# A change to a kernel

A Trainium2 kernel in raw Bass. Each change is traced through the code before it is run; then its result is given, and at the end why.

## The inputs

From the reference program:

~~~python
D_MODEL = 1024
BATCH = 1
SEQ = 512
DEPTH = 2
N_A_LAYERS = DEPTH // 2
N_B_LAYERS = DEPTH - N_A_LAYERS
HEAD_DIM = 128
GDN_HEADS = 6
GDN_WIDTH = GDN_HEADS * HEAD_DIM
CONV_WIDTH = 4
CHUNK = 64
FOX_HEADS = 6
FOX_WIDTH = FOX_HEADS * HEAD_DIM
Q_BLOCK = 128
MEM_LEN = 256
MEM_HEADS = 4
MEM_HEAD_DIM = 64
MEM_WIDTH = MEM_HEADS * MEM_HEAD_DIM
MIX_WIDTH = GDN_WIDTH + MEM_WIDTH
A_IN_WIDTH = 4 * GDN_WIDTH + 2 * GDN_HEADS + MEM_WIDTH
B_IN_WIDTH = FOX_WIDTH + MEM_WIDTH
KV_WIDTH = 2 * FOX_WIDTH + FOX_HEADS
FFN_HIDDEN = 2816
EPS = 1e-6
NEG_INF = -1e30
kernel_name = "yoco_gdn_fox_macaron_memory"
~~~

The reference program's inputs, by name, type and shape:

~~~text
x: float32 [1, 512, 1024]
mem: float32 [1, 256, 1024]
ffn1_norm: float32 [2, 1024]
ffn1_w_gate_up: float32 [2, 1024, 5632]
ffn1_w_down: float32 [2, 2816, 1024]
mix_norm: float32 [2, 1024]
ffn2_norm: float32 [2, 1024]
ffn2_w_gate_up: float32 [2, 1024, 5632]
ffn2_w_down: float32 [2, 2816, 1024]
gdn_w_in: float32 [1, 1024, 3340]
gdn_conv: float32 [1, 4, 2304]
gdn_A_log: float32 [1, 6]
gdn_dt_bias: float32 [1, 6]
gdn_out_norm: float32 [1, 128]
fox_w_in: float32 [1, 1024, 1024]
w_out: float32 [2, 1024, 1024]
mem_norm: float32 [1024]
mem_w_kv: float32 [2, 1024, 512]
kv_norm: float32 [1024]
kv_w: float32 [1024, 1542]
kv_b_f: float32 [6]
final_norm: float32 [1024]
~~~

## The kernel

This version passes the check below. Parts that the changes do not touch are left out, as marked.

~~~python
import math
from contextlib import ExitStack
import concourse.bass as bass
from concourse import mybir
F32 = mybir.dt.float32
F32R = mybir.dt.float32r
ALU = mybir.AluOpType
ACT = mybir.ActivationFunctionType
AX_X = mybir.AxisListType.X
P = 128
D_MODEL = 1024
SEQ = 512
# ... lines 13 to 25 left out
KT = D_MODEL // P
# ... lines 27 to 39 left out
MEM_AFTER = (4, 5, 6, 7)
MEM_VALUES_AFTER = 8
HEAD_UNITS = 10
BLOCK = 32
# ... lines 44 to 49 left out
K_UNITS, Q_UNITS, V_UNITS, QM_UNIT, Z_UNITS = (1, 2, 3), (4, 5, 6), (7, 8, 9), 10, (11, 12, 13)
# ... lines 51 to 70 left out
PAIRS = KT // 2
BLOCK_W = PAIRS * P
DIRECT_W = 3 * BLOCK_W
T4, T2, T3 = 0, 1, 2
S1, S2, S4, S3 = 0, 1, 2, 3
DONE = 5
# ... lines 77 to 79 left out
LATE_T = 1
# ... lines 81 to 84 left out
def unit_plan(phases):
    first_unit, first_group, sizes = {}, {}, []
# ... lines 87 to 89 left out
        first_unit[name], first_group[name] = len(sizes), group
# ... lines 91 to 112 left out
def build_trunk(nc, mem, x, ffn1_norm, ffn1_gu, ffn1_down, mix_norm, ffn2_norm, ffn2_gu, ffn2_down,
# ... lines 114 to 116 left out
    first_unit, first_group, unit_words = unit_plan(phases)
# ... lines 118 to 129 left out
    fed_by = {"up0": "xtr0", "gdnin0": "down0", "up1": "wout0", "kv0": "down1", "up2": "kv0",
              "foxin0": "down2", "up3": "wout1"}
    with ExitStack() as ctx:
# ... lines 133 to 258 left out
        core = Region(x_at, X_BYTES)
# ... lines 260 to 346 left out
        raw_in = [sem(f"raw_in{s}") for s in range(2)]
# ... lines 348 to 367 left out
        pool_sum, dve_sum = sem("pool_sum"), sem("dve_sum")
        direct_hi, direct_lo, sums_hi, sums_lo = (sem(n) for n in (
            "direct_hi", "direct_lo", "sums_hi", "sums_lo"))
        product_done, part_taken, gate_step, half_scaled = (sem(n) for n in (
# ... lines 372 to 424 left out
        def slot(u0):
            return u0 % 2
        feeds = {feeder: name for name, feeder in fed_by.items()}
        def seven_index(name):
            return SEVEN.index(name)
        def units_before(name):
            return NP * seven_index(name) - HEAD_UNITS
        def sums_made(name):
            return units_before(name) + seven_index(name) - 1
        def whole_first(name):
            return fed_by[name] in second_half
        def pair_step(feeder, kk, step):
            done = LATE_T
# ... lines 438 to 455 left out
        def weights_landed(u0, i=0):
            return 32 * (u0 // 2 + 1) + 32 * i
        block = ctx.enter_context(nc.Block())
        @block.sync
        def _(sp):
            def load(u0, parts, i=0, summed=None):
# ... lines 462 to 465 left out
                for dst, src in parts:
                    sp.dma_start(dst, src).then_inc(raw_in[slot(u0)], 16)
# ... lines 468 to 480 left out
            for name in phases:
                kind, idx = name[:-1], int(name[-1])
                u = first_unit[name]
                if kind == "xtr":
# ... lines 485 to 497 left out
                    for gu in (0, 1):
                        sp.dma_start(first_w[:, half:, gu, :],
                                     ffn_gu[0][:, half:, gu * FFN:gu * FFN + P]).then_inc(raw_in[0], 16)
# ... lines 501 to 604 left out
        def _(pe):
# ... lines 606 to 671 left out
            def operands(name):
                def of(kk):
                    even, odd, lo_cols, hi_cols = 2 * kk, 2 * kk + 1, slice(0, TOK), slice(TOK, SEQ)
                    if name == "B11":
                        return x_hi[:, even, lo_cols], x_lo[:, even, lo_cols]
                    if name == "T1":
                        return x_hi[:, even, hi_cols], x_lo[:, even, hi_cols]
                    if name == "B21":
                        return x_hi[:, odd, lo_cols], x_lo[:, odd, lo_cols]
                    if name == "B22":
                        return x_hi[:, odd, hi_cols], x_lo[:, odd, hi_cols]
                    t = {"T4": T4, "T2": T2, "T3": T3}[name]
                    return t_x[:, t, 0, kk, :], t_x[:, t, 1, kk, :]
                return of
# ... lines 686 to 690 left out
            def direct_at(u, q):
                return lambda kk: (slot(u), (3 * kk + q) * P)
            def sum_at(u, r):
                return lambda kk: (slot(u + 1), r * BLOCK_W + kk * P)
            def seven_regions(g0):
                b = bank_of(g0)
                lo_cols, hi_cols = slice(0, TOK), slice(TOK, SEQ)
# ... lines 698 to 700 left out
            def seven_product(dst, weights, x_of):
                for kk in range(PAIRS):
                    last = seven_part(dst, weights, x_of, kk, first=True, last=True)
                return last
            def whole_unit(name, u, g):
                x, b, s = seven_index(name), bank_of(g), slot(u)
                late = second_half[fed_by[name]]
                pe.wait_ge(lo_ready, u + 1)
                bank_free(g)
                for kk in range(PAIRS):
                    pe.wait_ge(pair_ready, pair_step(fed_by[name], kk, 3))
                    for c in (2 * kk, 2 * kk + 1) if kk else (1, 0):
                        for o in range(2):
# ... lines 714 to 723 left out
                            if c == KT - 1 and o == 0:
                                last.then_inc(product_done, DONE - 2)
                        if c in (4, 5):
                            last.then_inc(product_done, 1)
                last.then_inc(unit_done, 1)
            def seven_first(name, u, g):
                x = seven_index(name)
                to = seven_regions(g)
                early_sum = lambda kk: (slot(u), DIRECT_W + kk * P)
                last_pair = PAIRS - 1
                def part(product, weights, operand, kk, first=False, last=False):
                    return seven_part(to[product], weights, operands(operand), kk, first=first, last=last)
                pe.wait_ge(direct_lo, units_before(name) + 1)
                bank_free(g)
                for kk in range(last_pair):
                    pe.wait_ge(pair_ready, pair_step(fed_by[name], kk, 2))
                    pe.wait_ge(t_ready, PAIRS * x + kk + 1)
                    part(2, direct_at(u, 2), "B21", kk, first=True)
                    part(1, direct_at(u, 0), "B11", kk, first=True)
                    if kk == 0:
                        pe.wait_ge(sums_lo, sums_made(name) + 1)
                    part(5, early_sum, "T1", kk, first=True)
                    done = part(4, direct_at(u, 1), "T4", kk)
                done.then_inc(product_done, 1)
                pe.wait_ge(sums_lo, sums_made(name) + 2)
# ... lines 749 to 755 left out
                pe.wait_ge(pair_ready, pair_step(fed_by[name], last_pair, 2))
                part(2, direct_at(u, 2), "B21", last_pair)
                part(1, direct_at(u, 0), "B11", last_pair)
                part(5, early_sum, "T1", last_pair)
                pe.wait_ge(t_ready, PAIRS * x + last_pair + 1)
                part(4, direct_at(u, 1), "T4", last_pair, last=True).then_inc(product_done, 1)
                part(3, sum_at(u, S4), "B22", last_pair, last=True).then_inc(product_done, 1)
                part(6, sum_at(u, S2), "T2", last_pair, last=True).then_inc(product_done, 2)
                part(7, sum_at(u, S3), "T3", last_pair, last=True).then_inc(unit_done, 1)
            def seven_unit(name, u, g, n, i=0, spread=False):
                x = seven_index(name)
                to = seven_regions(g + n)
                pe.wait_ge(direct_lo, units_before(name) + n + 1 + 2 * i)
# ... lines 769 to 778 stand in the diff
                seven_product(to[5], sum_at(u, S1), operands("T1")).then_inc(product_done, 1)
                seven_product(to[6], sum_at(u, S2), operands("T2")).then_inc(product_done, 1)
                pe.wait_ge(lo_ready, u + n + 1 + 2 * i)
                pe.wait_ge(part_taken, units_before(name) + n + 1 + 2 * i)
                seven_product(to[3], sum_at(u, S4), operands("B22")).then_inc(product_done, 1)
                seven_product(to[7], sum_at(u, S3), operands("T3")).then_inc(unit_done, 1)
# ... lines 785 to 828 left out
            for name in phases:
                kind, idx = name[:-1], int(name[-1])
                u, g = first_unit[name], first_group[name]
# ... lines 832 to 855 left out
                elif name == "up0":
# ... lines 857 to 864 left out
                    for n in range(HEAD_UNITS):
                        nu = first_up_unit(n)
                        if n == 0:
                            unit(u, g, x_hi, x_lo, feed=KT * feeds_before[fed_by[name]], turn=turn_x)
# ... lines 869 to 916 left out
                elif kind == "up":
                    if whole_first(name):
# ... lines 919 to 921 left out
                    seven_unit(name, u, g, 1, spread=whole_first(name))
# ... lines 923 to 925 left out
                elif name == LAST_DOWN:
# ... lines 927 to 942 left out
                    for x in range(2):
                        for n, tiles in enumerate(LAST_TILES):
# ... lines 945 to 956 left out
                            for i, tokens in enumerate(groups):
                                if x == 0 and n == 0:
                                    pe.wait_ge(evac, g - 1 + i)
                                for k_at, c in enumerate(tiles):
                                    for t in tokens:
                                        toks = slice(t * P, (t + 1) * P)
                                        cols = slice(k_at * HALF_COLS, (k_at + 1) * HALF_COLS)
# ... lines 964 to 980 left out
                elif kind == "gdnin":
                    bz, by = bank_of(g + Z_UNITS[0]), bank_of(g + QM_UNIT)
# ... lines 983 to 1200 left out
                elif name == "wout0":
                    def mix_column(n, c, first, last, outs=range(2)):
                        hi, lo = gdn_mixed(c)
                        s = slot(u + n)
                        for o in outs:
                            at = c * 2 * P + o * P
                            done = split_products(ps[:, bank_of(g + n) + o, :], w_hi[s][:, at:at + P],
                                                  w_lo[s][:, at:at + P], hi, lo, first, last)
                        if last:
                            done.then_inc(unit_done, 1)
# ... lines 1211 to 1237 left out
                elif name == "wout1":
# ... lines 1239 to 1286 left out
                    for n in (2, 3):
# ... lines 1288 to 1292 left out
                        for c in range(KT):
                            if n == 2 and c == KT // 2:
                                pe.wait_ge(lo_ready, u + n + 1)
                            for o in range(2):
                                done = column(n, c, o, first=c == 0, last=c == KT - 1)
                        done.then_inc(unit_done, 1)
                elif kind == "kv":
                    stacked_unit(u, g, KT * feeds_before[fed_by[name]])
                    for n in range(1, 1 + HEADS):
                        unit(u + n, g + n, x_hi, x_lo, release=n == HEADS,
                             beside=(lambda c: c == 0 and spread_sum(fed_by[name])) if n == 1 else None,
                             part=LEAD_PARTS[name] if n == 1 else None)
                elif kind == "foxin":
# ... lines 1306 to 1381 left out
                    unit(u, g, x_hi, x_lo, feed=KT * feeds_before[fed_by[name]])
                    spread_sum(fed_by[name])
# ... lines 1384 to 1404 left out
        def _(act):
            def round_hi_part(u, part):
                s, half = slot(u), unit_words[u] // 2
                if part == 0:
                    act.wait_ge(raw_in[s], weights_landed(u))
# ... lines 1410 to 1413 left out
            def round_hi(u, i=0):
                if not isinstance(u, int) or u < units:
                    n, s = unit_words[u], slot(u)
                    act.wait_ge(raw_in[s], weights_landed(u, i))
# ... lines 1418 to 1425 left out
            def square_free(name, c, i=0):
                done = KT * sums_before[name] + c
                if done >= 2:
                    act.wait_ge(sum_ready, done - 1 + 2 * i)
# ... lines 1430 to 1460 left out
            def even_hi(name, kk):
                act.wait_ge(t_sum_ready, 4 * (PAIRS * seven_index(feeds[name]) + kk) + 1)
                nc.scalar.activation(x_hi[:, 2 * kk, :], even_f[name][:, kk, :], ACT.Copy).then_inc(pair_hi_ready, 1)
            def t_hi(name, kk):
                act.wait_ge(t_sum_ready, 4 * (PAIRS * seven_index(feeds[name]) + kk) + 4)
                nc.scalar.activation(t_x[:, :, 0, kk, :], t_f[:, :, 1, kk, :], ACT.Copy).then_inc(t_hi_ready, 1)
            def direct_round(u, m, pairs=slice(0, PAIRS), i=0):
                return nc.scalar.activation(direct(w_hi, slot(u))[:, pairs],
                                            direct_blocks(slot(u + m))[:, pairs, 1:4, :], ACT.Copy)
# ... lines 1470 to 1475 stand in the diff
                direct_round(u, 0).then_inc(direct_hi, 1)
                act.wait_ge(pool_sum, 2 * units_before(name) + 1)
                sum_round(slot(u), S1, S2, DIRECT_W).then_inc(sums_hi, 1)
            def seven_lead_more(name, u, columns):
                act.wait_ge(dve_sum, 2 * units_before(name) + 2)
                columns()
                sum_round(slot(u + 1), S2, S3, BLOCK_W).then_inc(sums_hi, 1)
            def seven_lead_last(name, u):
                act.wait_ge(pool_sum, 2 * units_before(name) + 2)
# ... lines 1485 to 1491 left out
            for name in phases:
                kind, idx = name[:-1], int(name[-1])
                u, g = first_unit[name], first_group[name]
                gain = gain_after.get(name)
                if kind == "xtr":
                    def load_x(n):
                        cols = slice(X_COLS[n] * P, X_COLS[n + 1] * P)
# ... lines 1499 to 1512 left out
                    def round_quarter(i, signal):
                        words = slice(i * FULL_UNIT // 4, (i + 1) * FULL_UNIT // 4)
                        nc.scalar.activation(w_hi[0][:, words], raw[0][:, words], ACT.Copy).then_inc(signal, 1)
                    for c in range(KT):
# ... lines 1517 to 1524 left out
                        if c == 3:
                            act.wait_ge(raw_in[0], weights_landed(0))
# ... lines 1527 to 1538 left out
                    act.wait_ge(raw_in[1], weights_landed(1))
# ... lines 1540 to 1554 left out
                elif kind == "up":
                    before = units_before(name)
                    done = DONE * before
                    if name == "up0":
# ... lines 1559 to 1562 left out
                        for n in range(HEAD_UNITS - 1):
# ... lines 1564 to 1566 left out
                            else:
                                act.wait_ge(raw_in[slot(u + nu + 2)], weights_landed(u + nu + 2))
                                act.wait_ge(unit_done, u + nu + 1)
                                direct_round(u + nu + 2, 0).then_inc(direct_hi, 1)
# ... lines 1571 to 1591 left out
                    def take_first(n, j, i=0, closed=1):
                        act.wait_ge(product_done, done + DONE * n + closed + 2 * DONE * i)
                        nc.scalar.activation(first_taken[:, j, :], ps[:, bank_of(g + n), 0:TOK],
                                             ACT.Copy).then_inc(part_taken, 2 if n == 1 and normed else 1)
                    def silu(n, j, i=0):
                        steps = 3 if n == 0 and normed else 0
# ... lines 1598 to 1600 left out
                    def take_whole():
                        act.wait_ge(unit_done, u + 1)
                        act.wait_ge(sum_ready, KT * (sums_before[fed_by[name]] + 1))
# ... lines 1604 to 1610 left out
                    def first_sums(n, product, i=0):
                        act.wait_ge(pool_sum, 2 * (before + n) + 1 + 4 * i)
                        act.wait_ge(dve_sum, 2 * (before + n) + 1 + 4 * i)
                        if n == 1 and normed:
                            sum_round(slot(u + 1), S1, S4, 0).then_inc(sums_hi, 3)
                        else:
                            act.wait_ge(product_done, product + 2 * DONE * i)
                            sum_round(slot(u + 1), S1, S4, 0).then_inc(sums_hi, 1)
                    def split_hi(n):
                        k = tile_at(n)
                        act.wait_ge(prod_ready, NP * idx + n + 1)
                        if k == T4_TILES:
                            act.wait_ge(product_done, done + DONE * (NP - 1) + 2)
                        if k == T2_TILES:
                            act.wait_ge(product_done, done + DONE * (NP - 1) + 4)
# ... lines 1626 to 1629 left out
                        if k == TAKEN_TILES:
                            act.wait_ge(evac, g + NP)
                        nc.scalar.activation(hid_hi[:, k, :], hid[:, k, :], ACT.Copy).then_inc(hid_hi_ready, 1)
                    def next_direct(n, i=0):
# ... lines 1634 to 1640 stand in the diff
                            act.wait_ge(product_done, done + DONE * n + 2 + 2 * DONE * i)
                            direct_round(u, n + 1, i=i).then_inc(direct_hi, 1)
                    def step(n, j, i=0, split=None):
# ... lines 1644 to 1652 stand in the diff
                            silu(0, 0)
                            first_sums(3, at + 4)
                            silu(1, 1)
                            return
                        if n:
                            if n > 1:
                                silu(n - 1, 1 - j, i)
                            take_first(n, j, i)
# ... lines 1661 to 1670 stand in the diff
                        act.wait_ge(dve_sum, 2 * (before + n) + 1)
                        act.wait_ge(unit_done, u + n)
                        sum_round(slot(u + 1), S1, S4, 0).then_inc(sums_hi, 1)
                        nc.scalar.activation(x_hi[:, 0:KT:2, TOK:], even_f["xtr0"][:, :, TOK:],
# ... lines 1675 to 1679 left out
                        take_first(n, n % 2)
                        next_direct(n)
                        first_sums(n + 1, done + DONE * n + 4)
                    normed = fed_by[name] != "kv0"
# ... lines 1684 to 1704 left out
                    take_first(NP - 1, 1)
                    for n in range(FREE_TILES, FREE_TILES + PAIRS):
                        split_hi(n)
                    act.wait_ge(product_done, done + DONE * (NP - 1) + 2)
# ... lines 1709 to 1783 left out
                elif kind == "gdnin":
                    qkv = [t[:, 2 * n:2 * n + 2, :] for t in (k, q, v) for n in range(HEADS // 2)]
                    tiles = [2 * m + o for m in (*range(3, 6), *range(0, 3), *range(6, 9)) for o in range(2)]
                    by = 2 * ((g + QM_UNIT) % 2)
# ... lines 1788 to 1799 left out
                    def token_values(m):
                        act.wait_ge(v_turned, m + 1)
                        b = (4, 6, by)[m]
# ... lines 1803 to 1805 left out
                    def values_ready(m):
                        act.wait_ge(u_prod, m + 1)
                        nc.scalar.activation(two_banks(v_tok, m), ps[:, by:by + 2, :], ACT.Copy).then_inc(u_ready, 1)
                    def token_keys(m):
                        act.wait_ge(k_turned, m + 1)
                        b = (4, 6, by)[m]
# ... lines 1812 to 1816 left out
                    for n in range(11):
                        if n == 0:
                            root_mean_square(fed_by[name], rstd[:])
# ... lines 1820 to 1927 left out
                elif name == "wout0":
                    for n in range(KT // 2):
# ... lines 1930 to 1935 left out
                        act.wait_ge(evac, g + n + 1)
                        even_source(name, n)
                        odd_hi(name, n)
                        late_hi(name, n)
# ... lines 1940 to 1945 stand in the diff
                    def memory_hi(t):
                        act.wait_ge(ma_pv, MT + t + 1)
                        nc.scalar.activation(fmem_hi[:, t, :], ps[:, (b1 + 1, 4)[t], :],
                                             ACT.Copy).then_inc(mix_hi, 1)
# ... lines 1950 to 1962 left out
                    for n in range(KT // 2):
# ... lines 1964 to 1967 left out
                        act.wait_ge(evac, g + n + 1)
                        even_source(name, n)
                        odd_hi(name, n)
                        late_hi(name, n)
# ... lines 1972 to 1977 stand in the diff
                    for n in range(1 + HEADS):
                        up = u + HEADS + 1
                        if n == HEADS:
                            act.wait_ge(unit_done, up)
                            odd_hi(name, PAIRS - 1)
                            even_hi(name, PAIRS - 1)
                            seven_lead_last(feeds[name], up)
                        elif n == HEADS - 1:
                            seven_lead(feeds[name], up)
# ... lines 1987 to 1999 left out
                        if n == HEADS - 1:
# ... lines 2001 to 2004 left out
                            seven_lead_more(feeds[name], up,
                                            lambda: act.wait_ge(x_free, N_REL * releases[name] + HEADS))
                elif kind == "foxin":
                    b1 = 2 * ((g + 1) % 2)
                    root_mean_square(fed_by[name], rstd[:])
# ... lines 2010 to 2041 left out
        def _(dve):
            def cut_lo_part(u, part, hi_parts=None, part_signal=None):
# ... lines 2044 to 2048 left out
                cols = slice(part * half, (part + 1) * half)
# ... lines 2050 to 2076 left out
            def scaled(dst, g0, outs, scale, tokens=SEQ, signal=None):
                src = ps[:, bank_of(g0):bank_of(g0) + outs, 0:tokens]
                by = scale.rearrange("p (o n) -> p o n", o=1).broadcast_to([P, outs, tokens])
                nc.vector.tensor_tensor(dst, src, by, ALU.mult).then_inc(evac, 1)
            def pair_columns(name, kk):
                at = 4 * (PAIRS * seven_index(feeds[name]) + kk)
                gain = gain_after[name] + 2 * kk
                even_gain, odd_gain = gains[:, gain:gain + 1], gains[:, gain + 1:gain + 2]
                src, even, odd = even_f[name], h[:, 2 * kk, :], h[:, 2 * kk + 1, :]
                t2 = t_f[:, T2, 1, kk, :]
                def t_one():
                    dve.wait_ge(even_ready, at // 4 + 1)
                    nc.vector.scalar_tensor_tensor(src[:, kk, TOK:], even[:, TOK:], even_gain, src[:, kk, 0:TOK],
                                                   op0=ALU.mult, op1=ALU.subtract).then_inc(t_sum_ready, 1)
                def t_two():
                    dve.wait_ge(t_sum_ready, at + 1)
                    nc.vector.scalar_tensor_tensor(t2, odd[:, TOK:], odd_gain, src[:, kk, TOK:],
                                                   op0=ALU.mult, op1=ALU.subtract).then_inc(t_sum_ready, 1)
                def t_four_three():
                    dve.wait_ge(t_sum_ready, at + 2)
                    nc.vector.scalar_tensor_tensor(t_f[:, T4, 1, kk, :], odd[:, 0:TOK], odd_gain, t2,
                                                   op0=ALU.mult, op1=ALU.subtract).then_inc(t_sum_ready, 1)
                    nc.vector.tensor_tensor(t_f[:, T3, 1, kk, :], t2, src[:, kk, 0:TOK],
                                            ALU.subtract).then_inc(t_sum_ready, 1)
                def odd_lo():
                    dve.wait_ge(pair_hi_ready, pair_step(name, kk, 1))
                    nc.vector.scalar_tensor_tensor(x_lo[:, 2 * kk + 1, :], odd, odd_gain,
                                                   x_hi[:, 2 * kk + 1, :].bitcast(F32), op0=ALU.mult,
                                                   op1=ALU.subtract).then_inc(pair_ready, 1)
                def late_lo():
                    dve.wait_ge(pair_hi_ready, pair_step(name, kk, 2))
                    nc.vector.scalar_tensor_tensor(second_half[name][:, 1, kk, :], even[:, TOK:], even_gain,
                                                   second_half[name][:, 0, kk, :].bitcast(F32), op0=ALU.mult,
                                                   op1=ALU.subtract).then_inc(pair_ready, 1)
                def even_lo():
                    dve.wait_ge(pair_hi_ready, pair_step(name, kk, 3 if name in second_half else 2))
                    nc.vector.tensor_tensor(x_lo[:, 2 * kk, :], src[:, kk, :], x_hi[:, 2 * kk, :].bitcast(F32),
                                            ALU.subtract).then_inc(pair_ready, 1)
                def t_lo():
                    dve.wait_ge(t_hi_ready, at // 4 + 1)
                    nc.vector.tensor_tensor(t_x[:, :, 1, kk, :], t_f[:, :, 1, kk, :], t_x[:, :, 0, kk, :].bitcast(F32),
                                            ALU.subtract).then_inc(t_ready, 1)
                return t_one, t_two, t_four_three, odd_lo, even_lo, t_lo, late_lo
            def add_square(name, c):
                done = KT * sums_before[name] + c
                dve.wait_ge(sq_ready, done + 1)
                if c == 0:
                    dve.wait_ge(sum_zero, sums_before[name])
                else:
# ... lines 2126 to 2141 stand in the diff
                nc.vector.tensor_tensor(by_pair(sums[:, S2, :]), by_pair(sums[:, S1, :]), blocks[:, :, 1, :],
                                        ALU.subtract).then_inc(dve_sum, by)
                dve.wait_ge(dve_sum, at + 1 + 4 * i)
                nc.vector.tensor_tensor(by_pair(sums[:, S4, :]), blocks[:, :, 3, :], by_pair(sums[:, S2, :]),
                                        ALU.subtract).then_inc(dve_sum, 1)
            def direct_cut(u, m, pairs=slice(0, PAIRS)):
# ... lines 2148 to 2153 stand in the diff
                                        w_hi[s][:, cols].bitcast(F32), ALU.subtract).then_inc(signal, by)
            def seven_lead(name, u):
                dve.wait_ge(direct_hi, sums_made(name) + 1)
                direct_cut(u, 0).then_inc(direct_lo, 1)
                dve.wait_ge(sums_hi, sums_made(name) + 1)
                sum_cut(slot(u), S1, S2, DIRECT_W, sums_lo)
            def seven_lead_more(name, u):
                dve.wait_ge(sums_hi, sums_made(name) + 2)
# ... lines 2162 to 2183 left out
            for name in phases:
                kind, idx = name[:-1], int(name[-1])
                u, g = first_unit[name], first_group[name]
                gain = gain_after.get(name)
                if kind == "xtr":
# ... lines 2189 to 2191 left out
                    def cut_quarter(i, signal):
                        words = slice(i * FULL_UNIT // 4, (i + 1) * FULL_UNIT // 4)
# ... lines 2194 to 2237 left out
                elif kind == "up":
                    before = units_before(name)
                    done = DONE * before
                    normed = fed_by[name] != "kv0"
# ... lines 2242 to 2248 left out
                    if name == "up0":
# ... lines 2250 to 2257 left out
                        for n in range(HEAD_UNITS - 1):
# ... lines 2259 to 2262 left out
                            else:
                                second_sum(name, u + len(MEM_AFTER), n + 2)
                                dve.wait_ge(direct_hi, 1)
                                direct_cut(u + nu + 2, 0).then_inc(direct_lo, 1)
                            if n in MEM_AFTER:
                                t_one, t_two, t_four_three, _, _, t_lo, _ = pair_columns("xtr0", MEM_AFTER.index(n))
                                t_one()
                                t_two()
                                t_four_three()
                                t_lo()
# ... lines 2273 to 2303 left out
                    def steps_before(n):
                        return 4 * (before + n) - (1 if n == 1 and normed else 0)
                    def partial_sums(n, j, i=0):
                        b = bank_of(g + n)
                        up, gate = gate_up[:, j, 1, :], gate_up[:, j, 0, :]
                        dve.wait_ge(part_taken, before + n + 1 + 2 * i)
                        dve.wait_ge(product_done, done + DONE * n + 4 + 2 * DONE * i)
                        product_read(n, i)
                        nc.vector.tensor_tensor(two_halves(up), over_heads(first_taken[:, j, :], 2),
                                                two_halves(ps[:, b + 1, :]), ALU.add).then_inc(
                                                    gate_step, 4 if n == 1 and normed else 1)
                        dve.wait_ge(gate_step, steps_before(n) + 1 + 8 * i)
                        nc.vector.tensor_tensor(two_halves(gate), over_heads(up[:, TOK:], 2),
                                                two_halves(ps[:, b + 4, :]), ALU.add).then_inc(gate_step, 1)
                    def up_second(n, j, i=0):
                        dve.wait_ge(product_done, done + DONE * (n + 1) + 2 * DONE * i)
                        dve.wait_ge(gate_step, steps_before(n) + 2 + 8 * i)
                        nc.vector.tensor_tensor(gate_up[:, j, 1, TOK:], gate_up[:, j, 0, TOK:],
                                                ps[:, bank_of(g + n), TOK:], ALU.add).then_inc(gate_step, 1)
# ... lines 2323 to 2335 left out
                    def first_sums(n, i=0):
                        dve.wait_ge(sums_hi, sums_made(name) + n + 2 + 2 * i)
                        sum_cut(slot(u + 1), S1, S4, 0, sums_lo, by=3 if n == 1 and normed else 1)
# ... lines 2339 to 2343 left out
                    def next_direct(n, i=0):
                        if n == 0:
                            dve.wait_ge(direct_hi, sums_made(name) + 2)
                            direct_cut(u, 1, slice(0, PAIRS - 1))
# ... lines 2348 to 2361 stand in the diff
                        if n > 1 and not (n == 2 and normed):
                            gate_scale(n - 1, 1 - j, i)
# ... lines 2364 to 2370 stand in the diff
                            next_direct(0)
                        second_sum(name, u, n + 1, i)
                        if split is not None:
                            split_lo(split)
                        if n == 0:
                            dve.wait_ge(direct_hi, sums_made(name) + 3)
                            direct_cut(u, 1, slice(PAIRS - 1, PAIRS)).then_inc(direct_lo, 1)
                        else:
                            next_direct(n, i)
                        if n == 2 and normed:
                            gate_scale(1, 1)
                        if n == 1 and not normed:
# ... lines 2383 to 2386 left out
                        partial_sums(n, j, i)
                        first_sums(n + 1, i)
                        up_second(n, j, i)
                    def first_step(n):
                        plain_gates(n - 1, u + n - 1, g + n - 1)
                        first_sums(n)
# ... lines 2393 to 2397 left out
                        second_sum(name, u, n + 1)
                        next_direct(n)
                        partial_sums(n, n % 2)
                        first_sums(n + 1)
                        up_second(n, n % 2)
                    tail = NP - 1 - FREE_TILES
                    if name == "up0":
# ... lines 2405 to 2408 left out
                        with dve.Fori(0, (NP - HEAD_UNITS) // 2 - 2) as i:
                            for j in range(2):
                                step(HEAD_UNITS + 2 + j, j, i)
# ... lines 2412 to 2418 stand in the diff
                            step(n, n % 2)
                        with dve.Fori(0, (tail - 4) // 2) as i:
                            for j in range(2):
                                step(4 + j, j, i)
# ... lines 2423 to 2430 left out
                    partial_sums(NP - 1, 1)
                    for n in range(FREE_TILES + PAIRS, FREE_TILES + 2 * PAIRS - 2):
                        split_lo(n)
                    up_second(NP - 1, 1)
# ... lines 2435 to 2439 left out
                elif name == LAST_DOWN:
                    squares, norms = KT * sums_before[name], sums_before[name]
                    def half(x):
                        return slice(x * HALF_COLS, (x + 1) * HALF_COLS)
# ... lines 2444 to 2484 left out
                elif kind == "down":
                    def step(m, j, i=0):
# ... lines 2487 to 2499 left out
                        if leads:
                            cut_lo_part(u + 2 * m + 3, 0, LEAD_PARTS[feeds[name]], part_lo)
# ... lines 2502 to 2512 left out
                elif kind == "gdnin":
                    reciprocal_of_rms(fed_by[name], rstd[:])
# ... lines 2515 to 2547 left out
                    bz, by = bank_of(g + Z_UNITS[0]), bank_of(g + QM_UNIT)
# ... lines 2549 to 2585 left out
                    def keys_ready(m):
                        dve.wait_ge(w_prod, m + 1)
                        nc.vector.tensor_copy(k[:, 2 * m:2 * m + 2, :], ps[:, by:by + 2, :]).then_inc(w_ready, 1)
# ... lines 2589 to 2599 left out
                    for n in range(10):
                        dve.wait_ge(unit_done, u + n + 1)
                        b0 = bank_of(g + n)
                        if n == 0:
                            nc.vector.tensor_tensor(a_row[0:HEADS, :], ps[0:HEADS, b0, :],
                                                    rstd[0:HEADS, :], ALU.mult)
                            rows = slice(ROW_B, ROW_B + HEADS)
                            nc.vector.tensor_tensor(a_row[rows, :], ps[rows, b0, :], rstd[rows, :], ALU.mult)
                            for r0 in (0, ROW_B):
                                low_rows = slice(STACK + r0, STACK + r0 + HEADS)
# ... lines 2610 to 2664 left out
                    def odd_head(dst, m, signal):
                        dve.wait_ge(signal, m + 1)
                        b = (4, 6, by)[m] + 1
# ... lines 2668 to 2765 left out
                    def out_lo(a, b):
                        s, cols = slot(u + 15), slice(a * 2 * P, b * 2 * P)
# ... lines 2768 to 2796 left out
                elif name == "wout0":
                    for n in range(KT // 2):
# ... lines 2799 to 2808 left out
                        if n:
                            add_square(name, 2 * n - 1)
                        feed_pair(name, n)
                elif name == "wout1":
# ... lines 2813 to 2831 left out
                    for n in range(KT // 2):
# ... lines 2833 to 2843 left out
                        if n:
                            add_square(name, 2 * n - 1)
                        feed_pair(name, n)
                elif kind == "kv":
                    reciprocal_of_rms(fed_by[name], rstd[:])
                    for n in range(1 + HEADS):
                        dve.wait_ge(unit_done, u + n + 1)
                        up = u + HEADS + 1
                        if n == HEADS:
                            odd_lo, even_lo = pair_columns(name, PAIRS - 1)[3:5]
                            odd_lo()
                            even_lo()
                        if n == 0:
# ... lines 2857 to 2859 left out
                            low_rows = slice(STACK, STACK + HEADS)
# ... lines 2861 to 2878 left out
                        if 1 <= n <= PAIRS:
                            t_one, t_two, t_four_three, _, _, t_lo = pair_columns(name, n - 1)[:6]
                            t_one()
                            t_two()
                            t_four_three()
                            t_lo()
                        if n == HEADS - 1:
                            seven_lead(feeds[name], up)
                            second_sum(feeds[name], up, 0)
                            for kk in range(PAIRS - 1):
                                odd_lo, even_lo = pair_columns(name, kk)[3:5]
                                odd_lo()
                                even_lo()
                            seven_lead_more(feeds[name], up)
                        if n == HEADS:
                            seven_lead_last(up)
                elif kind == "foxin":
                    b0, b1 = bank_of(g), bank_of(g + 1)
                    reciprocal_of_rms(fed_by[name], rstd[:])
# ... lines 2898 to 2961 left out
        def _(pool):
# ... lines 2963 to 2970 left out
            def add_square(name, b, c, tokens=SEQ, i=0):
                done = KT * sums_before[name] + c
                pool.wait_ge(sq_ready, done + 1 + 2 * i)
                if done >= 1:
                    pool.wait_ge(sum_ready, done + 2 * i)
                nc.gpsimd.tensor_tensor(square_sum[:, 0:tokens], square_sum[:, 0:tokens],
                                        gate_up[:, b, 0, 0:tokens], ALU.add).then_inc(sum_ready, 1)
# ... lines 2978 to 2982 left out
            def first_sum(u, n, free, i=0, by=1):
                blocks = direct_blocks(slot(u + n))
                pool.wait_ge(raw_in[slot(u + n)], weights_landed(u + n, i))
                if free is not None:
                    pool.wait_ge(sums_lo, free + 2 * i)
                nc.gpsimd.tensor_tensor(by_pair(sums[:, S1, :]), blocks[:, :, 0, :], blocks[:, :, 2, :],
                                        ALU.add).then_inc(pool_sum, by)
# ... lines 2990 to 2995 left out
            for name in phases:
                kind, idx = name[:-1], int(name[-1])
                u = first_unit[name]
                if kind == "up":
                    before, sums_used = units_before(name), sums_made(name)
# ... lines 3001 to 3005 left out
                    def after_second(n, i=0):
                        pool.wait_ge(dve_sum, 2 * (before + n) + 2 + 4 * i)
                    def after_direct(n, i=0):
                        pool.wait_ge(direct_lo, before + n + 1 + 2 * i)
                    def step(n, j, i=0):
                        if n or fed_by[name] == "kv0":
                            first_sum(u, n + 1, sums_used + n + 2, i)
                        if n == 2:
                            product(0, 0)
                        if n > 1:
# ... lines 3016 to 3023 stand in the diff
                        for n in range(HEAD_UNITS - 1):
                            if n == HEAD_UNITS - 2:
                                pool.wait_ge(unit_done, u + n)
# ... lines 3027 to 3051 left out
                elif kind == "down" and name != LAST_DOWN:
                    clear_sum(name)
                    with pool.Fori(0, KT // 2) as i:
                        for j in range(2):
                            add_square(name, j, j, i=i)
                elif kind == "gdnin":
                    pool.wait_ge(sum_done, sums_before[fed_by[name]])
# ... lines 3059 to 3074 left out
                    def substitute(js):
                        for j in js:
                            below, done = BLOCK - 1 - j, j + 1
                            shape = [BLOCKS * SOLVES, below, done]
                            tmp = tri_tmp[0:BLOCKS * SOLVES, 0:below * done].rearrange("k (i c) -> k i c", c=done)
                            by_row = m[:, j, j + 1:BLOCK].rearrange("k (i o) -> k i o", o=1).broadcast_to(shape)
                            row = m[:, j:j + 1, 0:done].broadcast_to(shape)
                            tri_op(nc.gpsimd.tensor_tensor(tmp, by_row, row, ALU.mult))
                            rest = m[:, j + 1:BLOCK, 0:done]
# ... lines 3084 to 3117 left out
                elif kind == "wout":
                    clear_sum(name)
                    pool.wait_ge(evac, first_group[name] + 1)
                    first_sum(u + KT // 2, 1, None, by=3)
# ... lines 3122 to 3161 left out
~~~

## The check

Each version is built for the chip and then run in the instruction-level simulator with its race detector on. The run must end, and the outputs must be finite and agree with the reference within bounds. A version can fail by a data race, a semaphore race, a deadlock, NaN or inf, wrong values, a read of memory that it has not written, or a refusal by the build. The simulator fills memory that was never written with NaN and refuses most reads of bytes that still belong to an earlier tile. The race detector takes semaphore waits and drains, with what follows from them, as order. Queue order serves between TensorE's matmuls and transposes, except in the row-tile case below; on another engine it does not order a compute instruction's write after an earlier compute instruction's read, whatever the distance. It also counts as data races, when nothing orders them, two engines on one PSUM bank and 32-partition quadrant, reads included; two matmuls from different row tiles of one tiling mode into one bank and quadrant; and two Pool instructions in which different Q7 cores both read or both write the same 16 partitions, the cores being counted from each operand's start partition. A wait on an engine's compute instruction covers its earlier compute instructions. Most reads of SBUF or PSUM bytes last written under another tensor's name are refused, padding included.

## Change 1, to the kernel above

~~~diff
--- before.py
+++ after.py
@@ -769,10 +769,13 @@
                 bank_free(g + n, i)
                 seven_product(to[1], direct_at(u, 0), operands("B11")).then_inc(product_done, 1)
                 if spread:
+                    seven_product(to[2], direct_at(u, 2), operands("B21"))
                     spread_sum(fed_by[name], bank=bank_of(g) + 5)
                     pe.wait_ge(t_ready, PAIRS * (x + 1))
-                seven_product(to[4], direct_at(u, 1), operands("T4"))
-                seven_product(to[2], direct_at(u, 2), operands("B21")).then_inc(product_done, 1)
+                    seven_product(to[4], direct_at(u, 1), operands("T4")).then_inc(product_done, 1)
+                else:
+                    seven_product(to[4], direct_at(u, 1), operands("T4"))
+                    seven_product(to[2], direct_at(u, 2), operands("B21")).then_inc(product_done, 1)
                 pe.wait_ge(sums_lo, sums_made(name) + n + 2 + 2 * i)
                 if name == "up0" and n == HEAD_UNITS:
                     pe.wait_ge(pair_ready, LATE_T)
@@ -1470,6 +1473,13 @@
             def sum_round(s, r0, r1, at):
                 return nc.scalar.activation(w_hi[s][:, at:at + (r1 - r0) * BLOCK_W], sums[:, r0:r1, :].rearrange(
                     "p r n -> p (r n)"), ACT.Copy)
+            def whole_lead(name):
+                u, done = first_unit[name], DONE * units_before(name)
+                act.wait_ge(raw_in[slot(u + 1)], weights_landed(u + 1))
+                act.wait_ge(product_done, done + 1)
+                direct_round(u, 1, slice(0, PAIRS - 1)).then_inc(direct_hi, 2)
+                act.wait_ge(product_done, done + 2)
+                direct_round(u, 1, slice(PAIRS - 1, PAIRS)).then_inc(direct_hi, 1)
             def seven_lead(name, u):
                 act.wait_ge(raw_in[slot(u)], weights_landed(u))
                 act.wait_ge(unit_done, u - 1)
@@ -1634,7 +1644,7 @@
                         act.wait_ge(raw_in[slot(u + n + 1)], weights_landed(u + n + 1, i))
                         if n == 0:
                             act.wait_ge(product_done, done + 1)
-                            direct_round(u, 1, slice(0, PAIRS - 1)).then_inc(direct_hi, 2 if normed else 1)
+                            direct_round(u, 1, slice(0, PAIRS - 1)).then_inc(direct_hi, 1)
                             act.wait_ge(product_done, done + 2)
                             direct_round(u, 1, slice(PAIRS - 1, PAIRS)).then_inc(direct_hi, 1)
                         else:
@@ -1644,9 +1654,16 @@
                         at = done + DONE * n
                         if n:
                             last_sums(n, i)
+                        if n == 0 and normed:
+                            first_sums(1, None)
+                            return
                         if n == 1 and normed:
+                            take_first(1, 1)
+                            next_direct(1)
                             root_mean_square(fed_by[name], rstd[:], bank=bank_of(g) + 5)
                             take_whole()
+                            first_sums(2, at + 4)
+                            return
                         if n == 2 and normed:
                             take_first(2, 0)
                             next_direct(2)
@@ -1661,10 +1678,10 @@
                         if split is not None:
                             split_hi(split)
                         next_direct(n, i)
-                        if n == 0 and not normed:
+                        if n == 0:
                             take_first(0, 0, closed=3)
                         first_sums(n + 1, at + 4, i)
-                        if n == 1 and not normed:
+                        if n == 1:
                             silu(0, 0)
                     def first_step(n):
                         act.wait_ge(pool_sum, 2 * (before + n) + 1)
@@ -1940,6 +1957,8 @@
                         even_hi(name, n)
                         for c in (2 * n, 2 * n + 1):
                             square(name, c % 2, c, h[:, c, :])
+                        if n == PAIRS - 1:
+                            whole_lead(feeds[name])
                         t_hi(name, n)
                 elif name == "wout1":
                     b1 = 2 * ((g + 1) % 2)
@@ -1972,6 +1991,8 @@
                         even_hi(name, n)
                         for c in (2 * n, 2 * n + 1):
                             square(name, c % 2, c, h[:, c, :])
+                        if n == PAIRS - 1:
+                            whole_lead(feeds[name])
                         t_hi(name, n)
                 elif kind == "kv":
                     root_mean_square(fed_by[name], rstd[:])
@@ -2126,16 +2147,6 @@
                     dve.wait_ge(sum_ready, done)
                 nc.vector.tensor_tensor(square_sum[:], square_sum[:], gate_up[:, c % 2, 0, :],
                                         ALU.add).then_inc(sum_ready, 1)
-            def feed_pair(name, kk):
-                t_one, t_two, t_four_three, odd_lo, even_lo, t_lo, late_lo = pair_columns(name, kk)
-                t_one()
-                odd_lo()
-                late_lo()
-                even_lo()
-                t_two()
-                t_four_three()
-                add_square(name, 2 * kk)
-                t_lo()
             def second_sum(name, u, m, i=0, by=1):
                 blocks, at = direct_blocks(slot(u + m)), 2 * (units_before(name) + m)
                 dve.wait_ge(pool_sum, at + 1 + 4 * i)
@@ -2148,6 +2159,25 @@
                 return nc.vector.tensor_tensor(direct(w_lo, slot(u))[:, pairs],
                                                direct_blocks(slot(u + m))[:, pairs, 1:4, :],
                                                direct(w_hi, slot(u))[:, pairs].bitcast(F32), ALU.subtract)
+            def feed_pair(name, kk):
+                t_one, t_two, t_four_three, odd_lo, even_lo, t_lo, late_lo = pair_columns(name, kk)
+                t_one()
+                odd_lo()
+                late_lo()
+                even_lo()
+                t_two()
+                t_four_three()
+                add_square(name, 2 * kk)
+                if kk == PAIRS - 1:
+                    fed = feeds[name]
+                    u = first_unit[fed]
+                    dve.wait_ge(direct_hi, sums_made(fed) + 2)
+                    direct_cut(u, 1, slice(0, PAIRS - 1))
+                    dve.wait_ge(direct_hi, sums_made(fed) + 3)
+                    direct_cut(u, 1, slice(PAIRS - 1, PAIRS)).then_inc(direct_lo, 2)
+                    add_square(name, KT - 1)
+                    second_sum(fed, u, 1, by=3)
+                t_lo()
             def sum_cut(s, r0, r1, at, signal, by=1):
                 cols = slice(at, at + (r1 - r0) * BLOCK_W)
                 nc.vector.tensor_tensor(w_lo[s][:, cols], sums[:, r0:r1, :].rearrange("p r n -> p (r n)"),
@@ -2348,14 +2378,6 @@
                         else:
                             dve.wait_ge(direct_hi, sums_made(name) + n + 3 + 2 * i)
                             direct_cut(u, n + 1).then_inc(direct_lo, 1)
-                    def whole_step():
-                        dve.wait_ge(direct_hi, sums_made(name) + 2)
-                        direct_cut(u, 1, slice(0, PAIRS - 1))
-                        dve.wait_ge(direct_hi, sums_made(name) + 3)
-                        direct_cut(u, 1, slice(PAIRS - 1, PAIRS)).then_inc(direct_lo, 2)
-                        second_sum(name, u, 1, by=3)
-                        add_square(fed_by[name], KT - 1)
-                        first_sums(1)
                     def step(n, j, i=0, split=None):
                         if n and not (n == 1 and normed):
                             gates(n - 1, 1 - j, i)
@@ -2364,7 +2386,13 @@
                         if n:
                             last_sums(n, i)
                         if n == 1 and normed:
+                            next_direct(1)
+                            second_sum(name, u, 2)
                             reciprocal_of_rms(fed_by[name], rstd[:])
+                            first_sums(2)
+                            partial_sums(1, 1)
+                            up_second(1, 1)
+                            return
                         if n == 2 and normed:
                             gate_scale(0, 0)
                         if n == 0:
@@ -2412,7 +2440,7 @@
                         step(NP - 2, 0)
                     else:
                         if normed:
-                            whole_step()
+                            first_sums(1)
                         else:
                             step(0, 0)
                         for n in range(1, 4):
@@ -3016,8 +3044,8 @@
                             after_second(n + 1, i)
                             product(n - 1, 1 - j, i)
                         after_direct(n + 1, i)
-                        if n == 0 and whole_first(name):
-                            after_second(1)
+                        if n < 2 and whole_first(name):
+                            after_second(n + 1)
                         third_sum(u, n + 1, i)
                     if name == "up0":
                         u = u + len(MEM_AFTER)
~~~

### Trace

1. The diff, hunk by hunk.
- PE `seven_unit`, spread only: product 2 comes before `spread_sum`, product 4 now carries the second `product_done`.
- ACT `whole_lead`: rounds the direct blocks of unit u+1 into `w_hi[slot(u)]`, `direct_hi` +2 and +1.
- ACT `next_direct(0)`: increment 1, never 2.
- ACT `step`: n=0 normed keeps only `first_sums(1, None)`; n=1 normed is reordered; two guards are simplified.
- ACT wout0 and wout1: `whole_lead` before `t_hi` of pair 3.
- DVE `feed_pair`: moved down; for kk=3 it gains the direct cuts, `add_square(KT-1)` and `second_sum(..., 1, by=3)` before `t_lo`. `whole_step` goes, leaving `first_sums(1)`.
- DVE `step(1)` normed: own order, then return.
- Pool: `after_second(n + 1)` for n<2 of a whole-first phase.

2. Can ACT overwrite `w_hi[slot(u)]` while `whole_unit` reads it? Column c of a whole unit, by the layout that `mix_column` uses, occupies words 256c to 256c+255. Direct pairs 0 to 2 are words 0 to 1151, within c=0 to 4; pair 3 is 1152 to 1535, ending with c=5. `if c in (4, 5): last.then_inc(product_done, 1)` gives done+1 and done+2, and `whole_lead` waits for each in turn. PE order 1,0,2,3,4,5 puts all smaller c first. The DVE cuts into `w_lo` wait on `direct_hi`, so they inherit this.

3. Does moving this into the feeder close a cycle? ACT at pair 3 waits for done+1 and done+2. PE reaches c=5 at kk=2, needing `pair_step(..., 2, 3)`, which DVE supplied in `feed_pair(name, 2)`. Pair 3 is not needed before c=6. DVE runs odd, late and even low parts of pair 3 before it waits on `direct_hi`, so c=6 and 7 are fed too. Before `whole_lead`, ACT executes `square` of c=7, needing `sum_ready` at 6 adds; those are columns 0 to 5, and column 5 is added by `if n: add_square(name, 2 * n - 1)` before the feed. Column 6 then goes before the DVE wait. `t_hi` is later on ACT and `t_lo` later on DVE; PE needs `t_ready` only in unit 1. No cycle in printed waits. The waits of `bank_free` and the cut behind `lo_ready` u+1 are left out in wout, but the removed `whole_step` began with a `direct_hi` wait that already required `whole_unit` to have run, with no printed cut before it in that block.

4. Counts. `direct_hi`: 2+1 takes it from sums_made to +3; DVE waits +2, then +3. Next `next_direct(1)` gives +4, and the wait is `sums_made + n + 3` = +4. `direct_lo` by 2 gives before+2, what `seven_unit` n=1 and Pool's `after_direct(1)` need. `dve_sum` by 3 gives 2·before+3 = at+1, then S4 gives at+2. Pool in wout supplies `pool_sum` by 3 = at+1. `second_sum` waits exactly at+1. Up2, not normed, had increment 1 in `next_direct(0)` already, so dropping the condition changes nothing there. Up0 does not come through `step(0)` in the printed calls.

5. Who calls the new code, with which names? `feeds["wout0"]` is up1 and `feeds["wout1"]` is up3; both are normed. `second_sum` and `direct_cut` are defined above `feed_pair`. `done` and `u` are local. `first_sums(1, None)` takes the branch that never uses `product`. That branch rounds rows 0 and 1 (S1, S2) after `pool_sum` at+1 and `dve_sum` at+1, so both are written.

6. The PE swap. Does product 4 after 2 release the weights correctly? The second increment guards `direct_round(u, 2)`, which overwrites all three direct blocks of `slot(u)`. Products 1, 2 and 4 use q=0, 2, 1, all issued before the increment on 4. The Trainium skill's "TensorE: Matmul & The Clock Gate" says MATMULs complete in program order, so product 2 is covered. The regions are left out; each product opens and ends its own run, and each is whole before the next starts. DVE reads PSUM only after count 4, so product 2 is not read earlier.

7. ACT `step(1)`: `last_sums`, `take_first(1, 1)`, `next_direct(1)`, root mean square, `take_whole`, `first_sums(2, at + 4)`. Does an early wait depend on a late one? `next_direct(1)` waits for done+7, after PE's T4, after `spread_sum` and `t_ready`. These need all eight squares and `t_lo` of pair 3, both in the finished feeder. PE's product 3 waits `part_taken` before+2, given by `take_first` with increment 2. `first_sums(2)` waits done+9, product 6, whose sums were made in the first sums. Nothing before product 6 needs `take_whole` in the printed PE lines. `take_first` used to follow the `sum_ready` wait of `take_whole`. Now Pool's `third_sum` for unit 1 follows `dve_sum` at+2, which DVE raises after `add_square(KT - 1)`.

8. DVE `step(1)`: `next_direct(1)`, `second_sum(2)`, reciprocal, `first_sums(2)`, `partial_sums`, `up_second`. Pool's `first_sum(u, 2)` waits `sums_lo` +3, raised by `first_sums(1)` with by=3, so `pool_sum` is reachable. Write after read of S4: `last_sums(1)` read it on DVE. Queue order does not serve, but `second_sum` waits on the `dve_sum` of its own S2 instruction before writing S4, which covers the earlier DVE read. S2 is written after `pool_sum` at+1, which follows both the low cut and Pool's third sum of unit 1.

9. The raw slot of unit u+2: the second sum now follows the direct cut, so a release resting on the direct cut would miss the second sum's reads. Pool's new `after_second(2)` waits 2(before+2)+2 before `third_sum`, so the third sum again follows every reader. Its `first_sum(2)` precedes that wait, so DVE can proceed. For n=2 on, the order on DVE is unchanged.

10. `partial_sums(1, 1)` writes `gate_up[:, 1, 0]`, the buffer of square 7. The reader is DVE's own `add_square(KT-1)`; the `gate_step` wait before that write covers it. `gate_step` by 4 from 4·before meets steps_before(1)+1 = 4·before+4. `first_sums(2)` writes `w_lo[slot(u+1)]` after `sums_hi` +4, which ACT raises only after product 6.

11. Weighing. Counts, weight overwrites, the reuse of `sums` and the wait chains all close. The remaining uncertainty is in unseen lines: `bank_free`, the SP loads in wout, the aliasing of `sums`, and `seven_regions`. The riskiest new access is the direct round of unit u+1 over a whole unit still being multiplied, closed by `act.wait_ge(product_done, done + 2)`. The forecast is a pass; a deadlock or data race through an unseen line is the likeliest alternative.

Verdict before the run: it passes the check (chance of passing: 77 in 100).

### Result

The version passed the check. It also gave the right result on a Trainium2 chip.

## Why change 1 passed

A near version failed with a data race:

~~~text
RaceCondition: Single-core race (core 0)
WRITE(raw0_62) without proper synchronization with prior op READ(raw0_62) which is DVE instruction #578, but this WRITE is only synchronized with DVE instructions through #577. The current op is SDMA packets on HWDGE queue of SP (qSPDynamicHW) engines 0,1,2,3,4,5,6,7,8,9,10,11,12,13,14,15 (#150 on engine 0).
Prior Instruction I-10735 : DVE TensorTensor wait:S[pool_sum]>=29 out=[dt.float32@sums_81_set+512:[[2048, 128], [1, 512]]] in=[dt.float32@sums_81_set:[[2048, 128], [1, 512]], dt.float32@raw0_62_set+128:[[2048, 128], [512, 4], [1, 128]]] op=AluOpType.subtract  update:S[dve_sum]++1
[cut]
~~~

From that version to this one:

~~~diff
--- before.py
+++ after.py
@@ -3045,6 +3045,6 @@
                             product(n - 1, 1 - j, i)
                         after_direct(n + 1, i)
-                        if n == 0 and whole_first(name):
-                            after_second(1)
+                        if n < 2 and whole_first(name):
+                            after_second(n + 1)
                         third_sum(u, n + 1, i)
                     if name == "up0":
~~~

The easiest place to break is the raw slot of unit u+2. DVE's new order is `next_direct(1)`, then `second_sum(name, u, 2)`, so the direct cut is no longer that slot's last DVE reader. Previously `second_sum` came first, and Pool's `after_direct(n + 1, i)` covered both reads.

For n=1 the old guard `if n == 0 and whole_first(name):` adds nothing. Pool's `third_sum` can then run once the cut is done. SP's release lines are left out; the load likely rests on that Pool instruction.

The message fits up1. With 22 units per phase, its `units_before` is 12, and m=2 gives the `pool_sum` wait 2·14+1 = 29. The prior read, DVE #578, subtracts raw block 1 into `sums` row S2, the first instruction of `second_sum`. The SP load into raw0 was ordered only through #577, likely the direct cut.

`if n < 2 and whole_first(name):` with `after_second(n + 1)` makes Pool wait for `dve_sum` 2·14+2 = 30, the S4 instruction after #578. At n=0 the same guard covers unit 1, also cut before its second sum. From n=2 on, `second_sum` still precedes `next_direct`, so `after_direct` is enough. The rule is the checker's: a wait on an engine's compute instruction covers that instruction and the engine's earlier compute instructions, not its later ones, as the message shows for #577 and #578; the waits come from the code.

The trace in hindsight. The forecast was right. Step 9 decided it: it saw that the second sum now follows the direct cut, that a release resting on the cut would miss its reads, and that `after_second(2)` closes this. The near version's race is exactly that. 

Step 6 rested on the left-out `seven_part` and `seven_regions`, step 8 on the left-out `last_sums`, and step 9 on the left-out SP release. Step 3 left the waits of `bank_free` and the cut behind `lo_ready` open. The pass settles those doubts, and the aliasing of `sums`, for the checker; the chip run shows a right result. Step 11 ranked the early direct round as riskiest, while the shown near failure was at the slot of step 9.

To carry over. When a change moves one reader of a load buffer behind the instruction whose semaphore leads to the buffer's release, check for every unit so reordered that the release now waits for the later reader.
